# A change to a kernel

A Trainium2 kernel in Tile. Each change is traced through the code before it is run; then its result is given, and at the end why.

## The inputs

From the reference program:

~~~python
D_MODEL = 1024
BATCH = 1
SEQ = 1024
DEPTH = 2
DEC_BATCH = 8
DEC_SEQ = 1
PAST_LEN = 2048
PAGE_SIZE = 128
MIX_WIDTH = D_MODEL
S5_WIDTH = MIX_WIDTH // 2
S5_GROUP = 16
S5_GROUPS = S5_WIDTH // S5_GROUP
S5_STATE = 64
DIFF_HEAD_DIM = 64
DIFF_HEADS = (MIX_WIDTH - S5_WIDTH) // (2 * DIFF_HEAD_DIM)
DIFF_QK = 2 * DIFF_HEADS * DIFF_HEAD_DIM
DIFF_V = DIFF_HEADS * 2 * DIFF_HEAD_DIM
AB_IN = S5_WIDTH + 2 * DIFF_QK + DIFF_V
LRU_WIDTH = MIX_WIDTH // 2
LRU_BLOCKS = 8
LRU_BLOCK = LRU_WIDTH // LRU_BLOCKS
LRU_C = 8.0
CONV_WIDTH = 4
POOL_WIDTH = MIX_WIDTH - LRU_WIDTH
POOL_WINDOWS = (2, 4, 8, 16)
POOL_GROUP = POOL_WIDTH // len(POOL_WINDOWS)
POOL_BUF = max(POOL_WINDOWS) - 1
CD_IN = 2 * LRU_WIDTH + POOL_WIDTH
FFN_HIDDEN = -((-8 * D_MODEL) // (3 * 256)) * 256
ROPE_THETA = 10000.0
NORM_EPS = 1e-6
SUBLN_EPS = 1e-5
Q_BLOCK = 128
N_AB_LAYERS = (DEPTH + 1) // 2
N_CD_LAYERS = DEPTH // 2
kernel_name = 'hybrid_s5_diffattn_rglru_pool_step'
~~~

The reference program's inputs, by name, type and shape:

~~~text
x_prompt: float32 [1, 1024, 1024]
x_sample: float32 [8, 1, 1024]
cache_k: float32 [1, 160, 128, 8, 64]
cache_v: float32 [1, 160, 128, 4, 128]
page_table: int32 [8, 16]
state_s5_re: float32 [1, 8, 32, 64]
state_s5_im: float32 [1, 8, 32, 64]
state_conv: float32 [1, 8, 3, 512]
state_lru: float32 [1, 8, 512]
state_pool: float32 [1, 8, 15, 512]
norm_mix: float32 [2, 1024]
norm_ffn: float32 [2, 1024]
norm_final: float32 [1024]
w_in_ab: float32 [1, 1024, 2048]
w_out_ab: float32 [1, 1024, 1024]
s5_a_re: float32 [1, 32, 64]
s5_a_im: float32 [1, 32, 64]
s5_log_dt: float32 [1, 32]
s5_b_re: float32 [1, 32, 64, 16]
s5_b_im: float32 [1, 32, 64, 16]
s5_c_re: float32 [1, 32, 16, 64]
s5_c_im: float32 [1, 32, 16, 64]
s5_d: float32 [1, 512]
s5_w_glu: float32 [1, 512, 512]
s5_b_glu: float32 [1, 512]
diff_lq1: float32 [1, 64]
diff_lk1: float32 [1, 64]
diff_lq2: float32 [1, 64]
diff_lk2: float32 [1, 64]
diff_subln: float32 [1, 128]
w_in_cd: float32 [1, 1024, 1536]
w_out_cd: float32 [1, 1024, 1024]
conv_w: float32 [1, 4, 512]
conv_b: float32 [1, 512]
lru_wa: float32 [1, 8, 64, 64]
lru_ba: float32 [1, 512]
lru_wx: float32 [1, 8, 64, 64]
lru_bx: float32 [1, 512]
lru_lambda: float32 [1, 512]
pool_w: float32 [1, 4, 128, 128]
pool_scale: float32 [1, 512]
ffn_w_gate: float32 [2, 1024, 2816]
ffn_w_up: float32 [2, 1024, 2816]
ffn_w_down: float32 [2, 2816, 1024]
~~~

## The kernel

This version passes the check below. Parts that the changes do not touch are left out, as marked.

~~~python
import math
from contextlib import ExitStack
import numpy as np
import concourse.bass as bass
from concourse import mybir
F32 = mybir.dt.float32
F32R = mybir.dt.float32r
BF16 = mybir.dt.bfloat16
I32 = mybir.dt.int32
AF = mybir.ActivationFunctionType
ALU = mybir.AluOpType
AX = mybir.AxisListType
PSUM = bass.MemoryType.PSUM
DRAM = bass.MemoryType.DRAM
SEQ = 1024
NS = 8
NT = SEQ + NS
# ... lines 18 to 23 left out
JC = 128
PI = math.pi
DOWN = [range(0, 8), range(8, 16), range(16, 22)]
HALF = ((0, 512), (512, 520))
WIDTH = {1: 512, 2: 512, 3: 520, 4: 512, 5: 520, 6: 520, 7: 520}
ORDER = (1, 5, 6, 3, 7, 2, 4)
ASUM = dict.fromkeys((3, 5, 6, 7), "gpsimd")
P, D = "gpsimd", "vector"
BLOW = {1: (D, P, D, P), 2: (D, P, P, P), 3: (D, D, D, P), 4: (D, D, D, D), 5: (D, D, D, D), 6: (D, D, D, D), 7: (D, P, D, D)}
SCE = ((D, D, D, D, P, P, D, P), (D, D, D, D, D, D, D, D))
BSUM = {5: (D, D, D, P), 6: (D, D, P, D), 7: (D, D, D, D), 4: (D, D, P, D)}
BTAG = ("t1", "t2")
# ... lines 36 to 43 stand in the diff
WS = 0
DLA = 3
MIDK = {1:1,2:1}
ESC = (4,)
DLOW = {7: D, 4: P}
WLOW = {3: P}
TAIL = True
TABLE = (True, True)
F_BUFS = 16
WINDOWS = (2, 4, 8, 16)
QK_ORDER = np.arange(512).reshape(8, 2, 32).transpose(0, 2, 1).reshape(-1)
S5_ORDER = np.arange(512).reshape(4, 8, 16).transpose(0, 2, 1).reshape(-1)
SWAP = [i ^ 1 for i in range(32)]
NI = 2
# ... lines 58 to 67 left out
def wtile(w):
    k, m = w.shape
# ... lines 70 to 72 left out
def pair(a):
    g = a.shape[0]
    return np.ascontiguousarray(a.reshape(g // 2, 128, -1).transpose(1, 0, 2).reshape(128, -1))
def prep(x_prompt, x_sample, cache_k, cache_v, page_table, state_s5_re, state_s5_im, state_conv,
# ... lines 77 to 180 left out
        c(lr[0:1])[None], c(lr[1:])[None],
        c(po[0:1])[None], c(po[1:])[None],
    )
class Ffn:
    def __init__(self, t, l, xs):
        self.t, self.l, self.x = t, l, xs
        self.xd = [t.dram.tile([128, NT], F32, tag=f"xd{l}{m}", name=f"xd{l}{m}") for m in range(8)]
        self.hd = [t.dram.tile([128, NT], F32, tag=f"hd{l}{j}", name=f"hd{l}{j}") for j in range(22)]
        self.B = {}
        self.was = self.s2 = None
        self.gu = self.first = True
# ... lines 192 to 198 stand in the diff
            sq = t.sm.tile([128, 520], F32, tag="t1", name="sq")[:, :n] if m else acc
            self.lastsq = nc.scalar.activation(sq, x, AF.Square)
            if m:
                nc.vector.tensor_tensor(acc, acc, sq, ALU.add)
        self.acc = acc
    def rsqrt(self, hf, pool):
        t, n, acc = self.t, HALF[hf][1], self.acc
        self.r = t.sm.tile([128, 9], F32, tag="rr", name="rr")
        t.token_rsqrt(acc, n, 1.0 / 1024, 1e-6, self.r[:, :(n + 127) // 128], t.pst("pn", pool), table=TABLE[hf])
    def norm(self, hf, pool):
        t, nc = self.t, self.t.nc
        o, n = HALF[hf]
        d = t.sm.tile([128, 520], F32, tag="t3", bufs=1, name="nd")
        R = t.R[:, o:o + n]
        for b, w in ((0, 256), (256, n - 256)):
            p = t.pst("pn", pool)
            t.spread(self.r[:, b // 128:(b + w + 127) // 128], w, p, d[:, b:b + w])
            self.lastR = nc.scalar.copy(R[:, b:b + w], p[:, :w])
    def scale(self, hf, ms):
        t, nc = self.t, self.t.nc
        o, n = HALF[hf]
        R = t.R[:, o:o + n]
        for i in ms:
            x = self.x[i][:, o:o + n]
            g = t.gains[:, (2 * self.l + 1) * 8 + i:(2 * self.l + 1) * 8 + i + 1]
            if SCE[hf][i] == D:
# ... lines 225 to 228 left out
    def operand(self, p, pool=None, scale=False):
        t, nc = self.t, self.t.nc
        n = WIDTH[p]
        self.B[p] = []
        for k in range(4):
            T = t.btile(pool[k] if isinstance(pool, tuple) else pool)
            H, L = T[:, :n], T[:, 520:520 + n]
            if scale:
                self.scale(1, (k + (p == 3) * 4,))
            add = lambda o, a, b, op: getattr(nc, BSUM[p][k]).tensor_tensor(o, a, b, op)
            b11, b12 = self.x[k][:, 0:512], self.x[k][:, 512:1032]
            b21, b22 = self.x[4 + k][:, 0:512], self.x[4 + k][:, 512:1032]
            if p == 1:
                s = b11
            elif p == 2:
                s = b21
            elif p == 3:
                s = b22
            elif p == 5:
                s = t.sm.tile([128, 520], F32, tag=BTAG[k % 2], name="bs")
                add(s[:, :512], b12[:, :512], b11, ALU.subtract)
                nc.scalar.copy(s[:, 512:], b12[:, 512:])
            elif p == 7:
                s = b22
                add(s, b22, b12, ALU.subtract)
            elif p == 6:
                s = b12
                add(s[:, :512], b22[:, :512], b11, ALU.add)
                nc.scalar.copy(s[:, 512:], b22[:, 512:])
            else:
                s = b21
                add(s, b21, b12[:, :512], ALU.subtract)
            nc.scalar.copy(H, s)
            getattr(nc, BLOW[p][k]).tensor_tensor(L, s, H.bitcast(F32), ALU.subtract)
            self.B[p].append((H, L))
    def early(self, i, pool):
        if i == 0:
            self.sums(0)
            self.rsqrt(0, pool)
        elif i == 1:
            self.norm(0, pool)
            self.scale(0, range(8 if self.l else ESC[0]))
        elif i == 2:
            if self.l == 0:
                self.sums(1)
                with self.t.after(self.t.lastd):
# ... lines 275 to 277 left out
        else:
            if self.l:
                self.sums(1)
            S = self.t.wst if self.l else self.t.S
            self.g0 = self.load(0, 0, S)
            self.w0 = [self.weights(p, self.g0, self.t.S) for p in (1, 2)]
            t = self.t.sm.tile([128, 9], F32, tag="re", name="re")
            self.t.nc.scalar.activation(t[:, 0:1], self.t.ones[:, 0:1], AF.Abs_reciprocal_sqrt)
    def load(self, u, j, pool):
# ... lines 287 to 289 left out
        for i in range(2):
            st = pool.tile([128, 8, 128], F32, tag="wst" if pool is t.wst else "S", name="wst")
            t.nc.sync.dma_start(st, ap[2 * j + i].rearrange("p (k m) -> p k m", m=128))
            sts += [st[:, 0:4], st[:, 4:8]]
        return sts
    def weights(self, p, st, pool=None):
        t, nc = self.t, self.t.nc
        s = self.wsum(p, st)
        if pool is t.S:
            W = t.btile(pool)[:, :1024].rearrange("p (i k m) -> p i k m", i=2, m=128)
        else:
            W = t.whl.tile([128, 2, 4, 128], F32R, tag="w", name="wp")
# ... lines 302 to 308 stand in the diff
        t, nc = self.t, self.t.nc
        if p in (1, 2, 4):
            return st[{1: 0, 2: 1, 4: 3}[p]]
        a11, a12, a21, a22 = st
        if p == 6 and self.s2 is not None:
            s, self.s2 = self.s2, None
            return s
        if p == 3 and self.was[0] == 5:
# ... lines 317 to 327 stand in the diff
        t, nc = self.t, self.t.nc
        V, A = nc.vector, nc.scalar
        W = W or self.weights(p, st)
        n = WIDTH[p]
        if side:
            pt = [t.pst("pd", t.pd) for _ in range(2)]
        elif p in (1, 2, 5):
            pt = pp.tile([128, 2, 512], F32, tag="pp", name="pd")
        else:
            pt = c[{3: 3}.get(p, 2)]
        if p in (1, 5):
            c[{1: 2, 5: 3}[p]] = pt
        for k in range(4):
            H, L = self.B[p][k]
            if mid and k == MIDK[p]:
                mid()
            for i, (o, w) in enumerate(((0, 256), (256, n - 256))):
                t.mm3(pt[i][:, :w] if side else pt[:, i, :w], W[:, 0, k], W[:, 1, k], H[:, o:o + w], L[:, o:o + w],
                      k == 0 and p in (1, 2, 5), k == 3, skip_group_check=True)
        if side:
            for i in range(2):
                self.lastc = A.copy(c[0][:, 256 * i:256 * i + 256], pt[i][:, :256])
            return
        m, e = pt[:, :, :256], pt[:, 1, 256:264]
        two = lambda x: x.rearrange("p (c n) -> p c n", c=2)
        c11, c21 = [None if x is None else two(x[:, 0:512]) for x in c[:2]]
        c12, c22, e12, e22 = [None] * 4
        if c[1] is not None:
            c12, c22 = [two(x[:, 512:1024]) for x in c[:2]]
            e12, e22 = [x[:, 1024:1032] for x in c[:2]]
        key, y, e1 = {1: (0, c11, None), 2: (0, c11, None), 4: (1, c21, None), 5: (3, c22, e22), 6: (2, c12, e12),
                      3: (2, c12, e12), 7: (3, c22, e22)}[p]
        for o, i in ((y, m), (e1, e)):
            if got is not None and o is not None:
                V.tensor_tensor(o, i, two(got), ALU.add)
            elif o is not None and key in c[4]:
                V.tensor_tensor(o, i, o, ALU.add)
            elif o is not None:
                with t.after(self.lastsq):
                    self.lastc = A.copy(o, i)
        c[4].add(key)
    def gate_up(self, S, pp):
        t, nc = self.t, self.t.nc
        pa = t.pd
        def slots(j):
            return [t.tile("c", pool=None if j else S) for _ in range(2)] + [None, None, set()]
        def ahead_weights():
            out = []
            for v in range(AHEAD):
                a12 = t.sm.tile([128, 520], F32, tag="t2" if v < 2 else "t1", name="wa")[:, :512]
                nc.sync.dma_start(a12, t.a[f"{('w_g', 'w_up')[v % 2]}{self.l}"][2 + v // 2 * 2, :, 512:1024])
                out.append(self.weights(2, (None, a12.rearrange("p (k m) -> p k m", m=128), None, None)))
            return out
        def ahead(Ws):
            y = t.tile("c", pool=APOOL and S)
            out = []
            for v, W in enumerate(Ws):
                out.append(y[:, 512 * v:512 * v + 512] if v < 2 else t.sm.tile([128, 520], F32, tag="t3", bufs=1, name="ca")[:, :512])
                self.product(2, None, [out[v], None, None, None, set()], pp, W, side=SIDE[v])
            return out
        def finish(j, g, u):
            for i in range(2):
                nc.vector.tensor_tensor(g[i], g[i], u[i], ALU.mult)
                if j < 10:
                    nc.gpsimd.dma_start(self.hd[2 * j + i], g[i])
            self.last = g
        cg, cu = slots(0), slots(0)
        g = self.load(0, 0, t.wst) if self.l == 0 else self.g0
        u = self.load(1, 0, S)
        self.product(1, None, cg, pp, self.w0[0], mid=lambda: self.rsqrt(1, pa))
        self.product(2, None, cg, pp, self.w0[1], mid=lambda: self.norm(1, pa))
        with t.after(self.lastsq):
            w0 = [self.weights(p, u) for p in (1, 2)]
# ... lines 401 to 405 left out
        with t.after(self.lastc) if CGATE else ExitStack():
            self.operand(3, scale=True)
        W6 = []
        for w, c in ((g, cg), (u, cu)):
            W5, W3 = [self.weights(p, w) for p in (5, 3)]
            W6.append(self.weights(6, w))
            self.product(5, w, c, pp, W5)
            self.product(3, w, c, pp, W3)
            if w is g:
                self.operand(7, S)
                self.operand(6, S)
        for p in (6, 7, 4):
            for i, (w, c) in enumerate(((g, cg), (u, cu))):
                self.product(p, w, c, pp, W6[i] if p == 6 else None)
            if p == 6:
                self.operand(4, (S, S, None, None))
        self.first = False
# ... lines 423 to 425 left out
        for j in range(1, 11):
            cg, cu = slots(j), slots(j)
            for v, c in ((0, cg), (1, cu)):
                w = self.load(v, j, S if v else t.wst)
# ... lines 430 to 438 left out
            finish(j, cg, cu)
    def operands(self, h, grp, S):
        t, nc = self.t, self.t.nc
        b11, b12, b21, b22 = [x[:, o:o + n] for x in h for o, n in HALF]
        out = {}
        def split(p, s):
            n = WIDTH[p]
            T = t.btile(S)
            H, L = T[:, :n], T[:, 520:520 + n]
            nc.scalar.copy(H, s)
            getattr(nc, DLOW.get(p, "vector")).tensor_tensor(L, s, H.bitcast(F32), ALU.subtract)
# ... lines 450 to 470 stand in the diff
        self.gu = False
        todo = [(ci, grp, k) for ci in chunks for grp in range(2) for k in range(len(DOWN[ci]) // 2)]
        staged = []
        def fetch():
            if todo:
# ... lines 476 to 482 stand in the diff
            grp, h = staged.pop(0)
            fetch()
            return self.operands(h, grp, S if grp else None)
        def raw(ci, m, grp, slot):
            nk = len(DOWN[ci])
            base = sum(len(c) for c in DOWN[:ci]) * 1024
            src = t.a[f"w_d{self.l}"][:, base + m * nk * 128:base + (m + 2) * nk * 128]
            src = src.rearrange("p (k m) -> p k m", m=128)
# ... lines 491 to 503 stand in the diff
                pt = pp.tile([128, 2, 512], F32, tag="pp", name="pd")
            n = WIDTH[p]
            for k in range(len(B)):
                H, L = B[k][p]
                for i, (o, w) in enumerate(((0, 256), (256, n - 256))):
# ... lines 509 to 517 stand in the diff
                nc.vector.tensor_tensor(y, pt[:, 1, 256:264], y, add)
        fetch()
        nxt = [build() for k in range(len(DOWN[chunks[0]]) // 2)]
        def load_x(n):
            for m in range(len(xs), n):
# ... lines 523 to 561 stand in the diff
class Trunk:
    def __init__(self, tc, a):
        self.tc, self.nc, self.a = tc, tc.nc, a
        self.qw, self.qm, self.qp, self.qa, self.q5 = [getattr(tc.nc, e) for e in QUEUES]
    def run(self):
        with ExitStack() as es:
# ... lines 568 to 574 stand in the diff
            self.S = pool("S", 24)
            self.pd = pool("pd", 2, space=PSUM)
            self.banks = [self.pd]
            self.nbank = 0
            self.mixer0()
            self.lru = None
            self.ffn(self.ffn0)
            self.mixer1()
            self.ffn(self.ffn1, last=True)
    def tile(self, name, dt=F32, pool=None):
        return (pool or self.S).tile([128, NT], dt, tag="S", name=name)
    def btile(self, pool=None):
        return (pool or self.S).tile([128, 1040], F32R, tag="S", name="b")
    def ttile(self, name):
        return self.T.tile([128, 1040], F32R, tag="T", name=name)
    def ctile(self, name, shape, dt=F32):
        return self.const.tile(shape, dt, tag=name, name=name)
    def cload(self, name, shape, src):
        t = self.ctile(name, shape)
        self.qm.dma_start(t, src)
# ... lines 595 to 602 left out
    def split(self, src, H, L):
        nc = self.nc
        nc.scalar.copy(H, src)
        nc.vector.tensor_tensor(L, src, H.bitcast(F32), ALU.subtract)
    def loadw_dma(self, ap, n=1024):
        st = self.wst.tile([128, 8, 128], F32, tag="wst", name="wst")
# ... lines 609 to 612 left out
    def splitw(self, st, b=8):
        H = self.whl.tile([128, 8, 128], F32R, tag="w", name="wh")
        L = self.whl.tile([128, 8, 128], F32R, tag="w", name="wl")
        self.split(st[:, :b], H[:, :b], L[:, :b])
        return H, L
    def loadw_s(self, ap, pool=None):
        st = self.wst.tile([128, 8, 128], F32, tag="wst", name="wst")
        self.qw.dma_start(st, ap.rearrange("p (k m) -> p k m", m=128))
        W = [self.tile(t, F32R, pool)[:, :1024].rearrange("p (k m) -> p k m", m=128) for t in ("wsh", "wsl")]
        self.split(st, *W)
        return W
    def mm3(self, p, WH, WL, XH, XL, first, last, **kw):
        mm = self.nc.tensor.matmul
        mm(p, WH, XH, start=first, stop=False, **kw)
        mm(p, WH, XL, start=False, stop=False, **kw)
        mm(p, WL, XH, start=False, stop=last, **kw)
# ... lines 629 to 633 left out
    def dense_k(self, Ws, X, mid=None, ks=range(8)):
        ps = [[self.pst("pd") for _ in cs] for _, cs in Ws]
        for i, k in enumerate(ks):
            H, L = X[k]
# ... lines 638 to 643 left out
    def dense(self, WH, WL, ks, X, sl, n):
        p = self.pst("pd")
        for i, k in enumerate(ks):
            H, L = X[i]
# ... lines 648 to 651 left out
        y = self.sm.tile([128, 512], F32, tag="t1", name="ny")[:, :n]
# ... lines 653 to 658 left out
    def token_rsqrt(self, src, n, inv, eps, r, p, es=None, table=False):
# ... lines 660 to 689 left out
        for _ in range(3):
# ... lines 691 to 699 left out
    def norm_sums(self):
        nc = self.nc
        acc = [self.sm.tile([128, 520], F32, tag="t1", name="acc")[:, :n] for _, n in HALF]
        for m in range(8):
            for (o, n), y, e in zip(HALF, acc, (nc.gpsimd, nc.vector)):
                sq = self.sm.tile([128, 520], F32, tag="t2", name="sq")[:, :n] if m else y
# ... lines 706 to 716 left out
    def norm_split(self, xs, which, Ws=()):
        nc = self.nc
        out = []
        for m in range(8):
            g = self.gains[:, which * 8 + m: which * 8 + m + 1]
            H = self.tile(f"xh{m}", F32R)
            L = self.tile(f"xl{m}", F32R)
# ... lines 724 to 726 left out
            if m < len(Ws):
                with self.after(self.lastx):
                    Ws[m] = self.splitw(Ws[m])
        return out
    def norm_rstd(self):
        nc = self.nc
        self.rtok = self.c0tile("rtok", [128, 9])
        for o, n in CT:
            for m in range(8):
                x = self.xs[m][:, o:o + n]
                nc.scalar.activation(x, x, AF.Square)
                if m:
                    acc = self.xs[0][:, o:o + n]
                    nc.vector.tensor_tensor(acc, acc, x, ALU.add)
            self.row_rstd(self.xs[0], o, n, self.rtok[:, o // 128:(o + n + 127) // 128])
    def row_rstd(self, acc, o, n, r=None):
# ... lines 743 to 745 left out
        self.token_rsqrt(acc[:, o:o + n], n, 1.0 / 1024, 1e-6, r, self.pst("pn", self.pa))
        p = self.pst("pn", self.pa)
        self.spread(r, n, p, self.sm.tile([128, 512], F32, tag="t3", bufs=1, name="nd"))
        self.lastr = nc.scalar.copy(self.R[:, o:o + n], p[:, :n])
    def ffn(self, f, last=False):
        nc, a, l = self.nc, self.a, f.l
        with ExitStack() as es:
            S = es.enter_context(self.tc.tile_pool(name=f"F{l}", bufs=F_BUFS))
            self.xs = xs = []
            with self.tc.tile_pool(name=f"pp{l}", bufs=3, space=PSUM) as pp:
                f.gate_up(S, pp)
                f.down(xs, S, pp, range(2 if last else 3))
            if not last:
                return
            self.banks = [es.enter_context(self.tc.tile_pool(name=f"pe{l}", bufs=6, space=PSUM))]
            self.pa = self.pd
            def load(j):
                t = self.tile("h")
                nc.sync.dma_start(t, f.hd[j])
                H, L = self.tile("hh", F32R), self.tile("hl", F32R)
                self.split(t, H, L)
                return H, L
            def down_last(ci):
                ch = DOWN[ci]
                nk = len(ch)
                base = sum(len(c) for c in DOWN[:ci]) * 1024
                hs = [load(j) for j in ch]
                W = []
                for i in range(nk):
                    W.append(self.loadw_s(a[f"w_d{l}"][:, base + i * 1024:base + (i + 1) * 1024], S if i >= WS else None))
                late = []
                for o, n in CL:
                    sl = slice(o, o + n)
                    acc = None
                    for m in range(8):
                        x = self.xs[m]
                        p = self.pst("pd")[:, :n]
                        for i in range(nk):
                            b = m * nk + i
                            WH, WL = W[b // 8]
# ... lines 786 to 792 stand in the diff
                        else:
                            acc = sq
                    p = self.pst("pn", self.pa)
                    nc.tensor.matmul(p[:, :n], self.ones, acc, start=True, stop=True)
                    v = self.sm.tile([128, 512], F32, tag="t3", bufs=1, name="nv")
                    nc.vector.tensor_scalar(v[:, :n], p[:, :n], 1.0 / 1024, 1e-6, ALU.mult, ALU.add)
                    self.rstd(self.R[:, sl], v[:, :n], n)
                    if late:
                        late.pop()()
                    def scale(sl=sl, end=o == CL[-1][0]):
                        for m in range(8):
                            y = self.xs[m][:, sl]
# ... lines 805 to 810 left out
                            q = (nc.sync, getattr(nc, YQ) if end else nc.gpsimd)[m % 2]
                            q.dma_start(a["y"][m * 128:(m + 1) * 128, sl], y)
                    late.append(scale)
                late.pop()()
            down_last(2)
    def out_proj(self, ws, mix, f):
        nc = self.nc
        for hf, (o, n) in enumerate(HALF):
            for m in range(0, 8, 2):
                W = [self.loadw(ws[m + i]) for i in range(2)]
                cs = ((o, 256), (o + 256, n - 256))
                if hf + m == 0:
                    ps = self.dense_k([(w, cs) for w in W], mix, ks=(4, 5, 6, 7, 0, 1, 2, 3))
                for i in range(2):
                    for c, (oc, nn) in enumerate(cs):
                        x = self.xs[m + i][:, oc:oc + nn]
                        p = self.dense(*W[i], range(8), mix, slice(oc, oc + nn), nn) if hf + m else ps[i][c]
                        nc.vector.tensor_tensor(x, p, x, ALU.add)
                if hf:
                    f.early(m // 2, self.pa)
    def load_x(self, src, m0, m1):
        for m in range(m0, m1):
            t = self.tile(f"x{m}")
            self.qw.dma_start(t, src[m * 128:(m + 1) * 128, :])
            self.xs.append(t)
    def after(self, ins):
        return self.tc.issue_after(ins.ins)
    def mixer0(self):
        tc, nc, a = self.tc, self.nc, self.a
        with ExitStack() as es:
            def pool(name, bufs, **kw):
                return es.enter_context(tc.tile_pool(name=name, bufs=bufs, **kw))
# ... lines 843 to 846 left out
            self.pa = esA.enter_context(tc.tile_pool(name="pa", bufs=2, space=PSUM))
            self.p5 = esA.enter_context(tc.tile_pool(name="p5", bufs=3, space=PSUM))
# ... lines 849 to 857 left out
            with tc.tile_pool(name="smp", bufs=1) as self.kv, ExitStack() as es5:
                self.Y = es5.enter_context(tc.tile_pool(name="s5", bufs=Y_BUFS))
# ... lines 860 to 865 left out
                Ws = [self.loadw_dma(a["w_u"][0])]
# ... lines 867 to 871 left out
                X = self.norm_split(self.xs, 0, Ws)
# ... lines 873 to 904 left out
                with tc.tile_pool(name="mix", bufs=8) as self.T:
# ... lines 906 to 912 left out
                    P = self.attn_scores(0, 0, 0)
                    tail = None
                    for i, (h, G) in enumerate(order):
                        nxt = loads[order[i + 1]] if i < 7 else iter(())
                        for qi in range(4):
# ... lines 918 to 925 left out
                            P = Pn
# ... lines 927 to 938 left out
                    for f in (fill, late):
                        for _ in f:
                            pass
                    X = self.attn_halves(512, 520, range(3))
                    xs = []
                    for m in range(8):
                        xs.append(self.tile(f"x{m}"))
                        self.qm.dma_start(xs[m], self.xp[m])
                    self.ffn0 = Ffn(self, 0, xs)
                    self.out_attn(xs, X, tail(), self.ffn0)
    def attn_mix(self):
        nc, a = self.nc, self.a
        X = self.attn_halves(0, 512)
        for m in range(8):
            if m % 2 == 0:
                W = self.loadw(a["w_o0"][4 + m // 2])
# ... lines 955 to 961 left out
    def attn_halves(self, o, n, heads=range(4)):
        X = []
        for h in heads:
# ... lines 965 to 967 left out
            H, L = HL[:, :n], HL[:, 520:520 + n]
            self.split(z, H, L)
            X.append((H, L))
        return X
    def out_attn(self, xs, X, last, f):
        nc, a = self.nc, self.a
        HL = self.ttile("ahl")
        H, L = HL[:, :520], HL[:, 520:]
        z = self.c0tile("azs", [128, NS])
        self.qm.dma_start(z, self.ao[3][:, SEQ:NT])
        self.split(z, H[:, 512:], L[:, 512:])
        self.split(last, H[:, :512], L[:, :512])
        X.append((H, L))
        for m in range(0, 8, 2):
            W = self.loadw(a["w_o0"][4 + m // 2])
            ps = [self.sc.tile([128, 2, 512], F32, tag="sc", name="pd") for _ in range(2)]
            seq = [(k, i) for k in range(4) for i in range(2)] if m == 0 else [(k, i) for i in range(2) for k in range(4)]
            for k, i in seq:
                for c in range(2):
                    sl = slice(c * 260, c * 260 + 260)
                    self.mm3(ps[i][:, c, :260], W[0][:, 4 * i + k], W[1][:, 4 * i + k], X[k][0][:, sl], X[k][1][:, sl],
                             k == 0, k == 3)
            for i in range(2):
                x = xs[m + i][:, 512:].rearrange("p (c n) -> p c n", c=2)
                self.lastd = nc.vector.tensor_tensor(x, ps[i][:, :, :260], x, ALU.add)
# ... lines 993 to 999 stand in the diff
        nc, a = self.nc, self.a
        rope = [self.tile(f"rope{i}") for i in range(2)]
        for i in range(2):
            self.qm.dma_start(rope[i], a["rope"][:, i * NT:(i + 1) * NT])
            nc.vector.tensor_tensor(rope[i], rope[i], self.R, ALU.mult)
        self.rope = rope
        l4 = self.tmp("t1")[:, 0:256]
        self.qm.dma_start(l4, a["lam4"].broadcast_to([128, 256]))
        pr = self.tmp("t2")[:, 0:128].rearrange("p (a b) -> p a b", b=64)
        nc.vector.tensor_tensor(pr, l4[:, 0:128].rearrange("p (a b) -> p a b", a=2),
                                l4[:, 128:256].rearrange("p (a b) -> p a b", a=2), ALU.mult)
        sm = self.c0tile("lsm", [128, 2])
# ... lines 1012 to 1025 left out
        mf = self.tmp("t1")[:, 0:128]
# ... lines 1027 to 1033 left out
        self.pt = self.c0tile("pt", [1, 128], I32)
        self.qm.dma_start(self.pt, a["pt"])
# ... lines 1036 to 1050 left out
    def proj_u(self, X, i, W, ps=()):
# ... lines 1052 to 1054 left out
        for c, (o, n) in enumerate(C3):
# ... lines 1056 to 1063 left out
    def proj_qk(self, X, isk, h):
# ... lines 1065 to 1079 left out
        H, L = self.tile("eh", F32R)[:, :SEQ], self.tile("el", F32R)[:, :SEQ]
# ... lines 1081 to 1085 left out
        dst = (self.kd if isk else self.qd)[h]
# ... lines 1087 to 1097 left out
    def proj_v(self, X, hf):
        nc, a = self.nc, self.a
        if hf == 0:
            self.V = [self.S.tile([128, 2, 512], F32, tag="S", name=f"v{i}") for i in range(4)]
            self.vsam = self.c0tile("vsam", [NS, 512])
        W = [self.loadw(a["w_v"][2 * hf + i]) for i in range(2)]
        cs = slice(hf * 256, hf * 256 + 256)
        for t in range(9):
# ... lines 1106 to 1108 left out
            for k in range(8):
                H, L = [w[:, 2 * (k % 4):2 * (k % 4) + 2].rearrange("p a b -> p (a b)") for w in W[k // 4]]
                XH, XL = X[k]
                mm = nc.tensor.matmul
# ... lines 1113 to 1115 left out
            dst = (self.V[t // 2][:, t % 2] if t < 8 else self.vsam)[:, cs]
# ... lines 1117 to 1121 left out
    def attn_load(self, h, G):
# ... lines 1123 to 1128 left out
        for half in range(2):
            src = self.qd[h][half][:, G * 512:G * 512 + 512].bitcast(F32R).rearrange("(c p) n -> p c n", c=2)
            nc.gpsimd.dma_start(Q[half * 64:half * 64 + 64], src)
        yield
        for c in range(2):
            if G:
                ks.append([self.tile(t, F32R)[:, :n] for t in ("KH", "KL")])
# ... lines 1136 to 1143 left out
    def attn_scores(self, h, G, qi):
        nc = self.nc
        Q, ks = self.qk[h, G]
        if qi == 0:
            self.sums = getattr(self, "sums", {})
            self.sums[h, G] = self.sm.tile([128, 2, 4], F32, tag="sums", name="sums")
        sm = self.sums[h, G][:, :, qi]
        nk = (4 * G + qi + 1) * 128
        mx = self.sm.tile([128, 2], F32, tag="mx", name="mx")
        both = None if G else self.sc.tile([128, 2, 512], F32, tag="sc", name="sc")
        P2 = None if G else self.tile("P")
        S, P = [], []
        for c in range(2):
            KH, KL = ks[c]
            ql = Q[:, c, qi * 128:qi * 128 + 128]
            ps = self.sc.tile([128, 1024], F32, tag="sc", name="sc") if G else both[:, c]
            for k0 in range(0, nk, 512):
                n = min(512, nk - k0)
                last = k0 + n == nk
                o = ps[:, k0:k0 + n]
                nc.tensor.matmul(o, ql, KH[:, k0:k0 + n], start=True, stop=False)
                nc.tensor.matmul(o, ql, KL[:, k0:k0 + n], start=False, stop=not last)
                if last:
                    nc.tensor.matmul(o[:, n - 128:n], self.identb, self.maskb, start=False, stop=True)
            if G:
                nc.vector.tensor_reduce(mx[:, c:c + 1], ps[:, :nk], AX.X, ALU.max, negate=True)
            S.append(ps[:, :nk])
            P.append(self.tile(f"P{c}")[:, :nk] if G else P2[:, c * 512:c * 512 + nk])
        if not G:
            nc.vector.tensor_reduce(mx, both[:, :, :nk], AX.X, ALU.max, negate=True)
        for c in range(2):
            nc.scalar.activation(P[c], S[c], AF.Exp, bias=mx[:, c:c + 1], accum_out=sm[:, c:c + 1])
        return P
    def attn_values(self, h, G, qi, P):
        nc = self.nc
        if qi == 0:
            self.wT = [self.S.tile([128, 2, 512], F32, tag="S", name=f"wT{i}") for i in range(2 * G + 2)]
        wT, sums = self.wT, self.sums[h, G]
        sm = sums[:, :, qi]
# ... lines 1183 to 1185 left out
        nc.vector.scalar_tensor_tensor(P[0], P[1], sm[:, 1:2], P[0], ALU.mult, ALU.add)
        for kb in range(0, qb + 1, 2):
            m = min(2, qb + 1 - kb)
            pt = self.pst("pT", self.pd)
            for i in range(m):
                nc.tensor.transpose(pt[:, i * 128:i * 128 + 128], P[0][:, (kb + i) * 128:(kb + i) * 128 + 128],
                                    self.ident)
            nc.scalar.copy(wT[kb // 2][:, 0:m, qi * 128:qi * 128 + 128],
                           pt[:, :m * 128].rearrange("p (a b) -> p a b", b=128))
        if qi < 3:
            return
        po = self.pst("po", self.px)
        nkb = 4 * G + 4
        for kb in range(nkb):
# ... lines 1200 to 1206 stand in the diff
            if h < 3 or G == 0:
                self.qa.dma_start(self.ao[h][:, G * 512:G * 512 + 512], dst)
            return dst
        return tail
    def subln(self, o, n, dst, pool, es=None, table=False):
        nc = self.nc
        sq = self.sm.tile([128, 512], F32, tag="t1", name="osq")
        nc.scalar.activation(sq[:, :n], o[:, :n], AF.Square)
        nb = (n + 127) // 128
        r = self.sm.tile([128, 9], F32, tag="rr", name="rr")[:, :nb]
        p = self.pst("psn", pool)
        self.token_rsqrt(sq, n, 1.0 / 128, 1e-5, r, p, es, table)
        d = self.sm.tile([128, 512], F32, tag="t2", name="od")
        p = self.pst("psn", pool)
        self.spread(r, n, p, d)
        nc.vector.scalar_tensor_tensor(dst[:, :n], o[:, :n], self.subg, p[:, :n], ALU.mult, ALU.mult)
    def load_page(self, dst, src, i):
        nc = self.nc
        with ExitStack() as es:
            if len(self.page_dmas) >= 8:
                es.enter_context(self.tc.issue_after(self.page_dmas[-8].ins))
            r = self.qp.value_load(self.pt[0:1, i:i + 1], min_val=0, max_val=NPOOL - 1)
        d = self.qp.dma_start(dst, src[bass.ds(r, 1)].rearrange("o p n -> (o p) n"))
        self.page_dmas.append(d)
    def sample_steps(self):
        nc, a = self.nc, self.a
        st = {}
        def page(src, b, c):
            t = self.kv.tile([128, 512], F32, tag="kv", bufs=KV_BUFS, name="kv")
            self.load_page(t, a[src], b * NPAGE + c)
            return t
        def scores(ch):
            def f():
                if ch == 0:
                    st["s"] = [self.kv.tile([128, 1024], F32, tag=f"sq{i}", name="ss") for i in range(2)]
# ... lines 1242 to 1250 left out
                nc.scalar.copy(st["s"][ch // 8][:, ch % 8 * 128:ch % 8 * 128 + 128], p[:, 0:128])
            return f
        def soft():
# ... lines 1254 to 1261 left out
            nc.scalar.copy(sn, p[:, 0:1])
# ... lines 1263 to 1289 left out
        def pv(g, c):
            def f():
# ... lines 1292 to 1317 left out
                if g == 1:
                    dst = self.c0tile("sd", [128, 32])
# ... lines 1320 to 1364 left out
    def s5_consts(self):
# ... lines 1366 to 1378 left out
        t1, t2 = t16(), t16()
# ... lines 1380 to 1433 left out
        for b in range(NB):
            self.kz.append(self.dram.tile([16, 2 * NI, 256], F32, tag=f"kz{b}", name=f"kz{b}"))
            self.q5.dma_start(self.kz[b][:, :, 0:128], zero)
        self.spo = T("s5spo", [128, 2, 16])
    def s5_params(self, i):
        nc, a = self.nc, self.a
        V, G = nc.vector, nc.gpsimd
        i0 = NI * i
        S = lambda shape, name, dt=F32: self.Y.tile(shape, dt, tag="Y", name=name)
        if True:
            E = S([128, 2, NI, JC], "E")
            Er, Ei = E[:, 0], E[:, 1]
            tt = self.tmp("t1")[:, :NI * 144].rearrange("p (i j) -> p i j", i=NI)
# ... lines 1447 to 1469 left out
            ci = self.cc[:, 1, i0:i0 + NI].unsqueeze(2).broadcast_to(sh)
# ... lines 1471 to 1532 left out
    def s5_data(self, i, U, E, CLr, CLi, SU, TG):
        nc, a = self.nc, self.a
        V, G = nc.vector, nc.gpsimd
        i0 = NI * i
        S = lambda shape, name, dt=F32: self.Y.tile(shape, dt, tag="Y", name=name)
# ... lines 1538 to 1541 left out
        if True:
# ... lines 1543 to 1565 left out
            W = S([128, 2, NI, JC], "W")
# ... lines 1567 to 1618 left out
    def s5_mix(self):
# ... lines 1620 to 1624 left out
        for i in range(4):
# ... lines 1626 to 1629 left out
            H, L = [self.ttile(f"z{t}{i}")[:, :NT] for t in "hl"]
# ... lines 1631 to 1633 left out
        W = [self.loadw(a["w_glu"][i]) for i in range(2)]
        for o, n in CT:
# ... lines 1636 to 1644 left out
            for m in range(4):
                H, L = Z[m]
                nc.scalar.activation(H[:, sl], zs[m][:, sl], AF.Copy, scale=0.5)
                V.scalar_tensor_tensor(L[:, sl], zs[m][:, sl], 0.5, H[:, sl].bitcast(F32), ALU.mult, ALU.subtract)
        for m in range(8):
            if m % 2 == 0:
                W = self.loadw(a["w_o0"][m // 2])
# ... lines 1652 to 1654 left out
            for o, n in CT:
                p = self.dense(*W, range(m % 2 * 4, m % 2 * 4 + 4), Z, slice(o, o + n), n)
                t0, t1 = o // JC, min(o + n, SEQ) // JC
# ... lines 1658 to 1663 left out
    def lru_consts(self):
        V = self.nc.vector
        lam = self.cols[:, 16:20]
        ab, z, z2, acc = [self.ctile(f"sp{n}", [128, 4]) for n in range(4)]
# ... lines 1668 to 1688 left out
    def mixer1(self):
        nc, a = self.nc, self.a
        V = nc.vector
        with ExitStack() as es:
            def pool(name, bufs, **kw):
                return es.enter_context(self.tc.tile_pool(name=name, bufs=bufs, **kw))
# ... lines 1695 to 1699 left out
            X = self.norm_split(self.xs, 2)
            r = self.norm_sums()
            W = [self.loadw(a["w_i1"][m]) for m in (4, 8)]
            first = {4: self.dense_k([(W[0], C3)], X)[0]}
# ... lines 1704 to 1715 left out
            def proj(m, dst, o0):
                W = None if m in first else self.loadw(a["w_i1"][m])
# ... lines 1718 to 1776 left out
            def pooling(g):
# ... lines 1778 to 1789 left out
                while n < w:
                    lo = 15 - (w - 2 * n)
                    dst = Pt("pb")
                    V.tensor_tensor(dst[:, lo:15 + SEQ], cur[:, lo:15 + SEQ], cur[:, lo - n:15 + SEQ - n], ALU.add)
                    cur, n = dst, 2 * n
# ... lines 1795 to 1801 left out
                for o, n in C3:
                    p = self.pst("pp", self.pa)
                    nc.tensor.matmul(p[:, :n], bd[:, 8 + g], po[:, o:o + n], start=True, stop=True)
                    y = self.tmp("t4")[:, :n]
                    nc.scalar.activation(y, p[:, :n], AF.Copy, scale=col(5, g))
                    self.qm.dma_start(od[g][:, o:o + n], y)
            od = [self.dram.tile([128, NT], F32, tag=f"od{i}", name=f"od{i}") for i in range(4)]
            hs = []
            for i in range(4):
                hs.append(lru(i))
# ... lines 1812 to 1815 left out
            for g in range(4):
                pool = T if g < 3 else Pt
                H, L = pool("mh", F32R), pool("ml", F32R)
                for o, n in C3:
                    y = self.tmp("t4")[:, :n]
                    self.qm.dma_start(y, od[g][:, o:o + n])
                    self.split(y, H[:, o:o + n], L[:, o:o + n])
                pools.append((H, L))
            gate(3, hs[3])
            mix = []
            for i in range(4):
                H, L = self.tile("mh", F32R), self.tile("ml", F32R)
                self.split(hs[i], H, L)
                mix.append((H, L))
            self.ffn1 = Ffn(self, 1, self.xs)
            self.out_proj(a["w_o1"], mix + pools, self.ffn1)
def body(tc, a):
    Trunk(tc, a).run()
def kernel(**inputs):
    import concourse.bacc as bacc
# ... lines 1836 to 1842 stand in the diff
    for name, shape in OUTS.items():
        a[name] = nc.dram_tensor(f"out_{name}", shape, F32, kind="ExternalOutput").ap()
    with tile.TileContext(nc) as tc:
        body(tc, a)
    r = run_bass_kernel_spmd(nc, [{f"in_{n}": v for n, v in arrays.items()}], core_ids=[0])
    return post({n: r.results[0][f"out_{n}"] for n in OUTS})
~~~

## The check

Each version is built for the chip and then run in the instruction-level simulator with its race detector on. The run must end, and the outputs must be finite and agree with the reference within bounds. A version can fail by a data race, a semaphore race, a deadlock, NaN or inf, wrong values, a read of memory that it has not written, or a refusal by the build. The simulator fills memory that was never written with NaN and refuses most reads of bytes that still belong to an earlier tile. Tile gives a tile its slot at its first write; tiles of one tag take their slots in the order in which the code first writes them, while other ready work may be reordered; a deadlock over slots is found when the kernel is built. The race detector takes semaphore waits and drains, with what follows from them, as order. Queue order serves between TensorE's matmuls and transposes, except in the row-tile case below; on another engine it does not order a compute instruction's write after an earlier compute instruction's read, whatever the distance. It also counts as data races, when nothing orders them, two engines on one PSUM bank and 32-partition quadrant, reads included; two matmuls from different row tiles of one tiling mode into one bank and quadrant; and two Pool instructions in which different Q7 cores both read or both write the same 16 partitions, the cores being counted from each operand's start partition. A wait on an engine's compute instruction covers its earlier compute instructions. Most reads of SBUF or PSUM bytes last written under another tensor's name are refused, padding included.

## Change 1, to the kernel above

~~~diff
--- before.py
+++ after.py
@@ -36,8 +36,12 @@
 AHEAD, APOOL = 3, 1
 WGATE = (5, 3, 6)
 WFIRST = {2: P, 5: P}
-DSUM = (P, P, P, D, D)
-ADOWN = {5: P, 6: P, 3: P, 7: P}
+DSUM = (D, D, P, D, D)
+ADOWN = {5: P, 6: D, 3: P, 7: D}
+ADMA = False
+T4_BUFS = 3
+WST_BUFS = 4
+SCRATCH = 4096
 SIDE = (True, False, True)
 CGATE = True
 YP, YQ = (), "scalar"
@@ -192,7 +196,7 @@
     def sums(self, hf):
         t, nc = self.t, self.t.nc
         o, n = HALF[hf]
-        acc = t.sm.tile([128, 520], F32, tag="t4", name="acc")[:, :n]
+        acc = t.sm.tile([128, 520], F32, tag="t4", bufs=T4_BUFS, name="acc")[:, :n]
         for m in range(8):
             x = self.x[m][:, o:o + n]
             nc.sync.dma_start(self.xd[m][:, o:o + n], x)
@@ -302,7 +306,7 @@
         W = W[:, :, :s.shape[1]]
         with t.after(self.lastR) if self.first and p in WGATE else ExitStack():
             nc.scalar.copy(W[:, 0], s)
-        e = (WLOW if not self.gu else WFIRST if self.first else {}).get(p, D)
+        e = (WFIRST if self.first else {}).get(p, D)
         getattr(nc, e).tensor_tensor(W[:, 1], s, W[:, 0].bitcast(F32), ALU.subtract)
         return W
     def wsum(self, p, st):
@@ -317,11 +321,11 @@
             self.s2 = self.wsum(6, st)
         if p == 6 and self.was[0] != 5:
             self.wsum(5, st)
-        s = t.sm.tile([128, 520], F32, tag="t4", name="as")
+        s = t.sm.tile([128, 520], F32, tag="t4", bufs=T4_BUFS, name="as")
         s = s[:, :128 * a22.shape[1]].rearrange("p (k m) -> p k m", m=128)
         x, y, op = {5: lambda: (a21, a22, ALU.add), 6: lambda: (self.was[1], a11, ALU.subtract),
                     3: lambda: (a12, self.was[1], ALU.subtract), 7: lambda: (a11, a21, ALU.subtract)}[p]()
-        getattr(nc, ASUM[p] if a11.shape[1] == 4 and self.gu else ADOWN[p]).tensor_tensor(s, x, y, op)
+        getattr(nc, ASUM[p]).tensor_tensor(s, x, y, op)
         self.was = p, s
         return s
     def product(self, p, st, c, pp, W=None, mid=None, got=None, side=False):
@@ -450,21 +454,40 @@
             out[p] = H, L
         tt = [getattr(nc, e).tensor_tensor for e in DSUM]
         if grp == 0:
-            split(1, b11)
-            tt[0](b22, b22, b12, ALU.subtract)
-            split(7, b22)
-            tt[1](b12[:, :512], b22[:, :512], b11, ALU.add)
-            nc.scalar.copy(b12[:, 512:], b22[:, 512:])
-            split(6, b12)
-        else:
             split(2, b21)
             split(3, b22)
-            tt[2](b12[:, :512], b12[:, :512], b11, ALU.subtract)
+            tt[0](b12[:, :512], b12[:, :512], b11, ALU.subtract)
             split(5, b12)
-            tt[3](b22[:, :512], b22[:, :512], b12[:, :512], ALU.subtract)
+            tt[1](b22, b22, b12, ALU.subtract)
+            split(6, b22)
+        else:
+            split(1, b11)
+            tt[2](b21, b21, b11, ALU.subtract)
+            tt[3](b22, b22, b12, ALU.subtract)
+            split(7, b22)
             tt[4](b21, b21, b22[:, :512], ALU.subtract)
             split(4, b21)
         return out
+    def down_weights(self, p, st, sums):
+        t, nc = self.t, self.t.nc
+        a11, a12, a21, a22 = st
+        hk = a22.shape[1]
+        def add(q, x, y, op):
+            s = t.sm.tile([128, 520], F32, tag="t4", bufs=T4_BUFS, name="as")
+            sums[q] = s[:, :128 * hk].rearrange("p (k m) -> p k m", m=128)
+            getattr(nc, ADOWN[q]).tensor_tensor(sums[q], x, y, op)
+        if p == 6:
+            add(5, a21, a22, ALU.add)
+            add(6, sums[5], a11, ALU.subtract)
+        elif p == 3:
+            add(3, a12, sums[6], ALU.subtract)
+        elif p == 7:
+            add(7, a11, a21, ALU.subtract)
+        s = {1: a11, 2: a12, 4: a22}[p] if p in (1, 2, 4) else sums[p]
+        W = t.whl.tile([128, 2, 4, 128], F32R, tag="w", name="wp")[:, :, :hk]
+        nc.scalar.copy(W[:, 0], s)
+        getattr(nc, WLOW.get(p, D)).tensor_tensor(W[:, 1], s, W[:, 0].bitcast(F32), ALU.subtract)
+        return W
     def down(self, xs, S, pp, chunks):
         t, nc = self.t, self.t.nc
         add = ALU.add
@@ -476,7 +499,7 @@
                 ci, grp, k = todo.pop(0)
                 h = []
                 for i in (k, k + len(DOWN[ci]) // 2):
-                    h.append(t.tile("h", pool=S if ci + grp == 0 else None))
+                    h.append(t.tile("h", pool=S))
                     nc.sync.dma_start(h[-1], self.hd[DOWN[ci][i]])
                 staged.append((grp, h))
         def build():
@@ -491,13 +514,13 @@
             hk = nk // 2
             b = t.wst.tile([128, 8, 128], F32, tag="wst", name="wst")
             nc.sync.dma_start(b[:, :nk], src[:, nk:])
-            if grp:
+            if grp == 0:
                 a = t.wst.tile([128, 8, 128], F32, tag="wst", name="wst")[:, :nk]
                 nc.sync.dma_start(a, src[:, :nk])
             else:
                 a = t.R[:, slot * 512:slot * 512 + hk * 128].rearrange("p (k m) -> p k m", m=128)
-                self.lastk = nc.sync.dma_start(a, src[:, :hk])
-            return [a[:, :hk], a[:, hk:nk] if grp else None, b[:, :hk], b[:, hk:nk]]
+                nc.sync.dma_start(a, src[:, :hk])
+            return [a[:, :hk], None if grp else a[:, hk:nk], b[:, :hk], b[:, hk:nk]]
         def mm(p, W, B, pt):
             first = pt is None
             if first:
@@ -509,9 +532,19 @@
                     t.mm3(pt[:, i, :w], W[:, 0, k], W[:, 1, k], H[:, o:o + w], L[:, o:o + w],
                           first and k == 0, k == len(B) - 1, skip_group_check=True)
             return pt
-        def acc(pt, m, hf):
+        flushed = [0]
+        def acc(pt, m, hf, last):
             o = 512 * hf
-            y = xs[m][:, o:o + 512].rearrange("p (c n) -> p c n", c=2)
+            two = lambda x: x[:, :512].rearrange("p (c n) -> p c n", c=2)
+            if ADMA and not last:
+                y = t.sm.tile([128, 520], F32, tag=BTAG[flushed[0] % 2], name="ya")
+                flushed[0] += 1
+                nc.scalar.copy(two(y), pt[:, :, :256])
+                if hf:
+                    nc.scalar.copy(y[:, 512:], pt[:, 1, 256:264])
+                nc.gpsimd.dma_start(xs[m][:, o:o + HALF[hf][1]], y[:, :HALF[hf][1]], accum_op=add)
+                return
+            y = two(xs[m][:, o:o + 512])
             nc.vector.tensor_tensor(y, pt[:, :, :256], y, add)
             if hf:
                 y = xs[m][:, 1024:1032]
@@ -523,39 +556,41 @@
                 xs.append(t.tile(f"x{m}"))
                 nc.sync.dma_start(xs[m], self.xd[m])
         load_x(4)
-        items = []
+        items, weights = [], []
         for ci in chunks:
+            seq = [(p, m) for m in range(0, 8, 2) for p in (6, 2, 5, 3)]
+            weights += [(ci, 0, p, m) for p, m in seq]
+            for n in range(3, 15, 4):
+                seq[n:n + 2] = seq[n:n + 2][::-1]
+            items += [(ci, 0, p, m, p == 2) for p, m in seq]
             for m in (0, 4):
-                st = []
-                items += [(ci, 0, st, i, m + 2 * i, p, p < 7 and i == 1) for p in (1, 6, 7) for i in range(2)]
-            for m in range(0, 8, 2):
-                st = []
-                items += [(ci, 1, st, 0, m, p, p == 4) for p in (5, 2, 3, 4)]
-        def prep(ci, grp, st, i, m, p, _):
-            if not st:
-                st += [raw(ci, m + 2 * j, grp, j) for j in range(2 - grp)]
-                if ci + grp == 0 and m == 4:
-                    with t.after(self.lastk):
-                        load_x(8)
-                        for j in range(2):
-                            nc.sync.dma_start(self.hd[20 + j], self.last[j])
-            W = self.weights(p, st[i])
-            if p == 3:
-                self.s2 = None
-            return W
-        Ws, bank, now = [], {}, None
-        for n, it in enumerate(items):
-            ci, grp, st, i, m, p, more = it
-            while len(Ws) <= min(n + DLA, len(items) - 1):
-                Ws.append(prep(*items[len(Ws)]))
+                seq = [(p, m + 2 * i) for p in (1, 7, 4) for i in range(2)]
+                weights += [(ci, 1, p, m) for p, m in seq]
+                items += [(ci, 1, p, m, p != 4 and m % 4 == 2) for p, m in seq]
+        raws, made = {}, {}
+        def prep():
+            ci, grp, p, m = weights.pop(0)
+            ms = (m, m + 2) if grp and m % 4 == 0 else (m,)
+            for j, mm in enumerate(ms):
+                if (ci, grp, mm) not in raws:
+                    raws[ci, grp, mm] = raw(ci, mm, grp, j), {}
+            if ci + grp == 0 and m == 2 and len(xs) < 8:
+                load_x(8)
+                for j in range(2):
+                    nc.sync.dma_start(self.hd[20 + j], self.last[j])
+            made[ci, grp, p, m] = self.down_weights(p, *raws[ci, grp, m])
+        bank, now = {}, None
+        for n, (ci, grp, p, m, more) in enumerate(items):
+            while weights and (len(made) <= n + DLA or (ci, grp, p, m) not in made):
+                prep()
             if (ci, grp) != now:
                 now, B, nxt = (ci, grp), nxt, []
-            key = i if grp == 0 else p if p in (2, 4) else 5
-            pt = mm(p, Ws[n], B, None if p in (1, 5, 2, 4) else bank[key])
-            bank[key] = pt
-            for mi, hf in {1: ((m, 0),), 6: ((m, 1),), 7: ((m + 1, 0), (m + 1, 1)), 5: ((m + 1, 1),), 2: ((m, 0),),
-                           3: ((m, 1),), 4: ((m + 1, 0),)}[p]:
-                acc(pt, mi, hf)
+            key = m, p == 2
+            bank[key] = pt = mm(p, made[ci, grp, p, m], B, None if p in (1, 6, 2) else bank[key])
+            last = ci == chunks[-1] and grp == 1
+            for mi, hf in {1: ((m, 0), (m, 1)), 7: ((m + 1, 1),), 4: ((m + 1, 0),), 6: ((m + 1, 0),), 5: ((m + 1, 1),),
+                           3: ((m, 1),), 2: ((m, 0),)}[p]:
+                acc(pt, mi, hf, last)
             new = ci if grp == 0 else ci + 1
             if more and new < chunks.stop and len(nxt) < len(DOWN[new]) // 2:
                 nxt.append(build())
@@ -568,7 +603,7 @@
             def pool(name, bufs, **kw):
                 return es.enter_context(self.tc.tile_pool(name=name, bufs=bufs, **kw))
             self.const = pool("const", 1)
-            self.wst = pool("wst", 2)
+            self.wst = pool("wst", WST_BUFS)
             self.whl = pool("whl", 4)
             self.sm = pool("sm", 2)
             self.dram = pool("dram", 1, space=DRAM)
@@ -786,7 +821,7 @@
                             H, L = hs[i]
                             self.mm3(p, WH[:, b % 8], WL[:, b % 8], H[:, sl], L[:, sl], i == 0, i == nk - 1)
                         nc.vector.tensor_tensor(x[:, sl], p, x[:, sl], ALU.add)
-                        sq = self.sm.tile([128, 512], F32, tag="t1" if m else "t4", name="sq")[:, :n]
+                        sq = self.sm.tile([128, 512], F32, tag="t1" if m else "t4", bufs=None if m else T4_BUFS, name="sq")[:, :n]
                         nc.scalar.activation(sq, x[:, sl], AF.Square)
                         if m:
                             nc.vector.tensor_tensor(acc, acc, sq, ALU.add)
@@ -993,7 +1028,7 @@
             f.early((0, 1, 3, 2)[m // 2], self.px)
         self.xs = xs
     def tmp(self, tag):
-        return self.sm.tile([128, 512], F32, tag=tag, name="tmp" + tag)
+        return self.sm.tile([128, 512], F32, tag=tag, bufs=T4_BUFS if tag == "t4" else None, name="tmp" + tag)
     def c0tile(self, name, shape, dt=F32):
         return self.c0.tile(shape, dt, tag=name, name=name)
     def attn_consts(self):
@@ -1200,7 +1235,7 @@
             q0 = max(0, kb - 4 * G) * 128
             nc.tensor.matmul(po[:, q0:512], self.V[kb // 2][:, kb % 2, h * 128:h * 128 + 128],
                              wT[kb // 2][:, kb % 2, q0:512], start=kb == 0, stop=kb == nkb - 1)
-        dst = self.sm.tile([128, 512], F32, tag="t4", name="od")
+        dst = self.sm.tile([128, 512], F32, tag="t4", bufs=T4_BUFS, name="od")
         nc.scalar.copy(dst, po)
         def tail():
             self.subln(dst, 512, dst, self.px, sums[:, 0], TAIL and h == 3 and G == 1)
@@ -1836,7 +1871,7 @@
     import concourse.tile as tile
     from concourse.bass_utils import run_bass_kernel_spmd
     arrays = prep(**{k: np.asarray(v) for k, v in inputs.items()})
-    nc = bacc.Bacc("TRN2", target_bir_lowering=False, num_devices=1)
+    nc = bacc.Bacc("TRN2", target_bir_lowering=False, num_devices=1, dynamic_dma_scratch_size=SCRATCH)
     a = {}
     for name, v in arrays.items():
         a[name] = nc.dram_tensor(f"in_{name}", v.shape, mybir.dt.from_np(v.dtype), kind="ExternalInput").ap()
~~~

### Trace

1. The diff in order.
 - Constants: `DSUM` and `ADOWN` change engines; `ADMA = False`, `T4_BUFS = 3`, `WST_BUFS = 4` and `SCRATCH = 4096` are new.
 - `sums`, `wsum`, `tmp`, the attention `dst` and `down_last`'s `sq`: tag `t4` gets 3 slots.
 - `weights`/`wsum`: the down-phase branches go.
 - `operands`: group 0 now holds operands 2, 3, 5, 6; group 1 holds 1, 7, 4.
 - `down_weights`: new, with a `sums` dict per block, tags `t4` and `w`.
 - `fetch`: every `h` tile comes from pool `S`.
 - `raw`: group 0 loads two `wst` tiles; group 1 loads one plus half of `R`.
 - `acc`: takes `last`, with an accumulating-DMA branch behind `ADMA`.
 - `items`, `weights`, `prep` and the main loop: new order, bank key and destination table.
 - `wst` gets 4 slots; `Bacc` gets a scratch size.

2. Space. `wst` grows by two tiles of 8 x 128 x 4 = 4096 bytes, 8192 in all. `t4` grows by one slot of 520 x 4 = 2080 bytes before padding. The scratch falls to 4096; the Trainium skill's SBUF page gives the descriptor carveout as 16 KiB, so 12288 bytes come back if the argument sets that carveout. Growth of about 10.3 KB is covered on that reading. Whether 4096 suffices for the descriptors is not settled by the printed lines.

3. Is the algebra of `operands` right? Group 0: `tt[0]` makes b12 − b11 over 512 columns (the last 8 stay b12), split as 5; `tt[1]` makes b22 − (b12 − b11) over 520, split as 6. Group 1: b21 − b11, then b22 − b12 split as 7, then b21 − b11 − b22 + b12 split as 4. Operands 2 and 3 are split from b21 and b22 before b22 is overwritten. The weight sums are a21+a22, that minus a11, a12 minus that, and a11−a21. All are Winograd's terms, with the sign of 4 folded in.

4. Is the destination table right? Group 0's bank holds P6, then P6+P5, then P6+P5+P3, added to (m+1,0), (m+1,1), (m,1); P2 goes to (m,0). Group 1's bank holds P1, added to (m,0) and (m,1); then P1+P7 to (m+1,1), and P1+P7+P4 to (m+1,0). So C11 = P1+P2, C12 = P1+P6+P5+P3, C21 = P1+P6+P7+P4, C22 = P1+P6+P5+P7. The block sums are correct for the first 512 columns of each half.

5. Weight slots (`whl` has 4). For group 0, `weights` runs 6₀ 2₀ 5₀ 3₀ 6₂ 2₂ 5₂ 3₂; the swap at index 3 gives items 6₀ 2₀ 5₀ 6₂ 3₀ 2₂ and so on. At n=0 four weights are made, at n=1 index 4 and at n=3 index 6, whose slot was freed by 5₀ at n=2. At n=4, index 7 can take the slot of 6₂, whose product is coded just before, at n=3. Can that deadlock? The product of 6₂ reads weights already made and starts a bank of its own; it does not depend on the copy that waits for its slot, so it is ready work that can go ahead. No cycle shows.

6. `t4`, three slots: 6₀ takes sums 5 and 6, 3₀ takes a third. 6₂'s first sum takes the slot of s5₀, whose last readers (`add(6)` and the weights of 5₀) are coded earlier; the next takes s6₀'s, read last by `add(3)` and weight 6₀. `wst`, four slots: two blocks of two tiles for group 0. For group 1 the pair (m, m+2) takes two `wst` tiles and `R[0:512]`, `R[512:1024]`; the load for m=4 is made only after the weights of m=0 and m=2. These close.

7. Operand pools. Group 0: 4 operands x 4 k = 16 tiles in `t.S`, plus 8 `x` tiles = 24, the pool's size. Group 1: 12 tiles in `S`, plus two fetched pairs of `h` (4) = 16 = `F_BUFS`. `self.last` still holds two `t.S` tiles when `load_x(8)` is coded, so two of the x loads must wait for the `self.hd[20 + j]` writes coded after them. Those writes need only `self.last`, not the x tiles, and may issue first. Builds per stage: group 0 has four items with `p == 2`; group 1 has m = 2 and 6, p = 1 and 7, four again. For chunk 2, hk = 3 and the length test stops them. No fault.

8. PSUM tiles (`pp`, 3 slots). Items 0, 1 and 3 start banks 6₀, 2₀, 6₂; item 5 starts 2₂ after 2₀'s single product and its `acc`. At most three are live.

9. `acc`, column by column. `ADMA` is false, so every call reaches the vector path. For hf = 1 it reads `pt[:, :, :256]` and then
`nc.vector.tensor_tensor(y, pt[:, 1, 256:264], y, add)`.
Are columns 256:264 of the second bank written before each such read? `mm` writes `((0, 256), (256, n - 256))` with `n = WIDTH[p]`. For 5, 3 and 7 the width is 520, so w = 264 and the columns are written. For 1, `WIDTH[1]` is 512, so w = 256: bank 1 receives columns 0 to 255 only.

10. Following p = 1: the new table has `1: ((m, 0), (m, 1))`, and key 1 starts a new tile (`None if p in (1, 6, 2)`). The calls are `acc(pt, m, 0, last)`, which reads the 512 written columns, then `acc(pt, m, 1, last)`, which also reads `pt[:, 1, 256:264]`. The first writer of those eight columns in this tile is product 7, several lines later in the loop (items run 1₀ 1₂ 7₀ 7₂). The removed table gave p = 1 only `(m, 0)` and gave `(m, 1)` to p = 6, which has width 520.

11. Can something else supply them? By the Trainium skill's PSUM page, `first_mm` clears the bits of the bank and not its data, so bytes outside the output keep what they held. Those are the columns of an earlier `pp` tile, for instance a product 6 or 5 of group 0, also named `pd` but another tile. No memset of `pt` exists in `mm`. The read therefore touches bytes not written under this tile. Arithmetically the eight columns should get zero from P1, so stale sums would also spoil the sample tokens in `xs[m][:, 1024:1032]`.

12. Weighing. The read occurs on every schedule, first at ci = 0, group 1, m = 0, in the down phase of the first layer. Slots, sums and algebra otherwise close, and nothing printed fails at build. The forecast is a refusal of the read of `pt[:, 1, 256:264]` after product 1; wrong sample columns would be its effect only if the read were allowed.

Verdict before the run: it reads memory that it has not written, or goes out of bounds (chance of passing: 4 in 100).

### Result

The version read memory that it had not written, or went out of bounds.

~~~text
RuntimeError: Attempt to read data for psum tensor pd_15417 (id: 447) accessed memory that's potentially conflicting with
  - pd_15102 (line 527, 
~~~

## Trying a fix

Steps 9 and 10 found it: `pd_15417` fits product 1's `pt`, whose columns 256:264 `acc` reads unwritten; `pd_15102`, with line 527, is the listed earlier tile, where the message is cut. `acc` must stop at `WIDTH[p]`, in the dormant `ADMA` branch too.

~~~diff
--- before.py
+++ after.py
@@ -534,5 +534,6 @@
             return pt
         flushed = [0]
-        def acc(pt, m, hf, last):
+        def acc(pt, m, hf, last, p):
+            n = min(HALF[hf][1], WIDTH[p])
             o = 512 * hf
             two = lambda x: x[:, :512].rearrange("p (c n) -> p c n", c=2)
@@ -541,11 +542,11 @@
                 flushed[0] += 1
                 nc.scalar.copy(two(y), pt[:, :, :256])
-                if hf:
+                if n > 512:
                     nc.scalar.copy(y[:, 512:], pt[:, 1, 256:264])
-                nc.gpsimd.dma_start(xs[m][:, o:o + HALF[hf][1]], y[:, :HALF[hf][1]], accum_op=add)
+                nc.gpsimd.dma_start(xs[m][:, o:o + n], y[:, :n], accum_op=add)
                 return
             y = two(xs[m][:, o:o + 512])
             nc.vector.tensor_tensor(y, pt[:, :, :256], y, add)
-            if hf:
+            if n > 512:
                 y = xs[m][:, 1024:1032]
                 nc.vector.tensor_tensor(y, pt[:, 1, 256:264], y, add)
@@ -591,5 +592,5 @@
             for mi, hf in {1: ((m, 0), (m, 1)), 7: ((m + 1, 1),), 4: ((m + 1, 0),), 6: ((m + 1, 0),), 5: ((m + 1, 1),),
                            3: ((m, 1),), 2: ((m, 0),)}[p]:
-                acc(pt, mi, hf, last)
+                acc(pt, mi, hf, last, p)
             new = ci if grp == 0 else ci + 1
             if more and new < chunks.stop and len(nxt) < len(DOWN[new]) // 2:
~~~

Product 1 now adds only its 512 written columns; products 3, 5 and 7 still add the eight sample columns. For those, P6+P5+P3 gives a11·b12 + a12·b22, and P6+P5+P7 gives a21·b12 + a22·b22, so nothing is missing from P1. Product 7 finds the bits of 256:264 cleared and overwrites. No slot or byte is added. The remaining risk is a race or a second unwritten read later in the run, which this refusal hid. Chance of passing: 86 in 100.

The patched version passed the check.

The run confirms the cure for the check; the patched version was not run on a chip. `n = min(HALF[hf][1], WIDTH[p])` keeps each accumulate within the columns its product wrote, adds no order and gives up nothing of the change. The hunk in the `ADMA` branch was not exercised, since `ADMA` is False; it mends the same slip there but is not proven.

## Why change 1 failed

The deciding rule is the check's: most reads of SBUF or PSUM bytes last written under another tensor's name are refused. In the kernel before the change, product 1 fed only `(m, 0)`; product 6, of width 520, was accumulated into the same tile before `(m, 1)` was read. On a chip the result would likely be harmed (not run): by the PSUM page `first_mm` clears bits, not data, so stale values would be added to `xs[m][:, 1024:1032]`.

The trace in hindsight. Steps 9 and 10 decided it, and step 11 rightly named an earlier `pd` tile as the source of the stale bytes. Step 2 left the scratch size open; steps 5 and 7 expected no deadlock from the wait on a weight slot and from the `self.hd` writes coded after `load_x(8)`. The patched version leaves those lines unchanged and passes, which settles all three for the check.

To carry over. When a change sends a partial product to a new output half, compare the columns written so far in that PSUM tile, by this product or an earlier one, with the columns the accumulate step reads. The half's width need not be the product's width.
